# A change to a kernel

A Trainium2 kernel in raw Bass for eight cores. Each change is traced through the code before it is run; then its result is given, and at the end why.

## The inputs

From the reference program:

~~~python
D_MODEL = 1024
BATCH = 8
SEQ = 2048
DEPTH = 1
D_MIX = D_MODEL
N_DN_HEADS = 4
DN_HEAD_DIM = 128
D_DN = N_DN_HEADS * DN_HEAD_DIM
D_SC = D_MIX - D_DN
DN_CONV = 4
SC_CONV = 3
CHUNK = 64
D_FF = 4 * D_MODEL
EPS = 1e-6
D_IN = 4 * D_DN + 2 * N_DN_HEADS + 3 * D_SC
SPLIT_OFFSETS = (3 * D_DN, 4 * D_DN, 4 * D_DN + N_DN_HEADS, 4 * D_DN + 2 * N_DN_HEADS,
                 4 * D_DN + 2 * N_DN_HEADS + D_SC, 4 * D_DN + 2 * N_DN_HEADS + 2 * D_SC)
def setup_inputs(seed: int = 0) -> dict:
    key = jax.random.key(seed)
    ks = jax.random.split(key, 20)
    L, D = DEPTH, D_MODEL
    def nrm(k, shape, scale):
        return jax.random.normal(k, shape, jnp.float32) * scale
    def gain(k, shape):
        return 1.0 + 0.02 * jax.random.normal(k, shape, jnp.float32)
    dt = jnp.exp(jax.random.uniform(ks[9], (L, N_DN_HEADS), jnp.float32,
                                    float(np.log(1e-3)), float(np.log(1e-1))))
    return {
        "x": jax.random.normal(ks[0], (BATCH, SEQ, D), jnp.float32),
        "c": jax.random.normal(ks[1], (BATCH, D), jnp.float32),
        "w_ada": nrm(ks[2], (L, D, 6 * D), 0.5 * D ** -0.5),
        "b_ada": nrm(ks[3], (L, 6 * D), 0.01),
        "pre_mix_norm_w": gain(ks[4], (L, D)),
        "post_mix_norm_w": gain(ks[5], (L, D)),
        "w_in": nrm(ks[6], (L, D, D_IN), D ** -0.5),
        "dn_conv_w": nrm(ks[7], (L, DN_CONV, 3 * D_DN), DN_CONV ** -0.5),
        "dn_a_log": jnp.log(jax.random.uniform(ks[8], (L, N_DN_HEADS), jnp.float32, 1.0, 16.0)),
        "dn_dt_bias": dt + jnp.log(-jnp.expm1(-dt)),
        "dn_norm_w": gain(ks[10], (L, DN_HEAD_DIM)),
        "sc_conv_w": nrm(ks[11], (L, SC_CONV, D_SC), SC_CONV ** -0.5),
        "w_out": nrm(ks[12], (L, D_MIX, D), D_MIX ** -0.5),
        "pre_ffn_norm_w": gain(ks[13], (L, D)),
        "post_ffn_norm_w": gain(ks[14], (L, D)),
        "w_ff1": nrm(ks[15], (L, D, D_FF), D ** -0.5),
        "w_ff2": nrm(ks[16], (L, D_FF, D), D_FF ** -0.5),
    }
~~~

## The kernel

This version passes the check below. Parts that the changes do not touch are left out, as marked.

~~~python
import contextlib
import numpy as np
import ml_dtypes
import concourse.bass as bass
import concourse.mybir as mybir
from concourse.bass_utils import run_bass_kernel_spmd
F32 = mybir.dt.float32
BF16 = mybir.dt.bfloat16
ALU = mybir.AluOpType
AF = mybir.ActivationFunctionType
NCORES = 8
SEQ = 2048
D = 1024
DIN = 3592
NH = 4
DH = 128
DFF = 4096
EPS = 1e-6
NT = SEQ // 128
GT = 4
NGR = NT // GT
GTOK = GT * 128
NEG = -1e9
WIN_C0 = [0, 512, 1024, 1536, 2056, 2568, 3080]
WIN_Q, WIN_Z, WIN_B, WIN_C, WIN_H = 0, 3, 4, 5, 6
GATE_C0 = 2048
TB = 2
NG = NT // TB
NHS = 8
NBLK = NG * 4
NPRE = 4
NACC = 3
DN_STEPS = 25
def v4(ap):
    return ap.rearrange("p (h n) -> p h n", h=4)
def bc_inner(col4):
    return col4.unsqueeze(2).to_broadcast([128, 4, 128])
def bc_mid(m):
    return m.unsqueeze(1).to_broadcast([128, 4, 128])
class Ticks:
    def __init__(self):
        self.parts = [{}, {}, {}]
        self.now = 0
        self.small = set()
    def room(self, lag):
        while any(self.now + lag + d in self.small for d in (-1, 0, 1)):
            lag += 1
        self.small.add(self.now + lag)
        return lag
    def put(self, part, lag, step):
        self.parts[part].setdefault(self.now + lag, []).append(step)
    def listed(self):
        end = max(max(p) for p in self.parts if p) + 1
        return [s for n in range(end) for p in self.parts for s in p.get(n, [])]
def spread(items, a, b):
    return [(a + (b - a) * (i + 0.5) / len(items), it) for i, it in enumerate(items)]
def order_a():
    tk = Ticks()
    def half(kind, idx, part, second):
        tk.put(0, 0, (kind, idx, part, second))
        if not second:
            return
        if kind == "q":
            g, c = idx // 12, idx % 12
            tk.put(2, 0, ("q", idx, 0, 2))
            for j in range(3):
                tk.put(2, 1 + j, ("q", idx, 0, 3 + j))
            tk.put(2, 4, ("q", idx, 0, 6))
            tk.put(2, 5, ("q", idx, 0, 7))
            if c < 8 and c % 2 == 1:
                tk.put(2, 6, ("ssq", g * 4 + c // 2, 0, 0))
                tk.put(2, tk.room(7), ("ssq", g * 4 + c // 2, 0, 1))
            if c == 7:
                for k in range(3):
                    tk.put(2, 10 + k, ("gb", g, 0, k))
                lag = tk.room(13)
                for k in range(3):
                    tk.put(2, lag + k, ("gb", g, 0, 3 + k))
        elif kind == "z":
            tk.put(2, 0, ("z", idx, 0, 2))
            tk.put(2, 0, ("z", idx, 0, 3))
        elif kind == "sc":
            tk.put(2, 0, ("sc", idx, part, 2))
            if part == 1:
                for j in range(3):
                    tk.put(2, 1 + j, ("sc", idx, 1, 3 + j))
        elif kind == "op":
            tk.put(2, 0, ("op", idx, part, 2))
    def ln_group(g, at, gap):
        for p in range(2):
            t0 = g * GT + 2 * p
            base = at + p * 4 * gap
            for a in range(2):
                for k in range(3):
                    tk.put(2, base + a * gap + k, ("ln", t0 + a, 0, k))
            tk.put(2, base + 2 * gap + 2, ("ht", t0 // 2, 0, 0))
            tk.put(0, base + 2 * gap + 3, ("ht", t0 // 2, 0, 1))
    delta = sorted([(t * DN_STEPS / 2.0 + k, t, k) for t in range(NT) for k in range(DN_STEPS)])
    ln_group(0, 0, 3)
    tk.now += 22
    at, ready, cur = 0, [], None
    for r in range(NGR + 1):
        more = r < NGR
        units = []
        if more:
            tk.put(0, 0, ("gates", r, 0, 0))
            tk.small.add(tk.now)
            units += spread([("q", r * 12 + c, 0) for c in range(12)], 0, 0.85)
        if r > 0:
            ss = []
            for i in range(4 * r - 4, 4 * r):
                ss += [("sc", i, 0), ("sc", i, 1), ("z", i, 0), ("sc", i, 2)]
            units += spread(ss, 0, 0.9)
        units = [it for _, it in sorted(units)]
        if r + 1 < NGR:
            ln_group(r + 1, 2, 6 if r > 0 else 3)
        ada = [("ada", j, 0, 0) for j in range(4, 12)] if r == 1 else []
        side = [[("lnb", t, 0, k)] for t in range(TB) for k in range(7)] if not more else []
        if side:
            side.append([("lnb", t, 0, 7) for t in range(TB)] + [("h2", 0, 0, 0)])
        n_dn = 0 if r == 0 else len([d for d in delta if d[0] < r * 50 or not more])
        n_tick = 2 * (len(units) + (8 if r > 1 else 2))
        start, t0 = at, tk.now
        while units or cur or at < n_dn or ada or side or (ready and not more):
            n = tk.now - t0
            if cur:
                half(*cur, 1)
                cur = None
            else:
                late = any(u[0] == "sc" for u in units)
                due = [x for x in ready if x[0] <= tk.now and not (x[1][1] // GT == r - 1 and (late or n < 54))]
                if due and (not units or (n // 2) % 4 == 3):
                    cur = due[0][1]
                    ready.remove(due[0])
                elif units:
                    cur = units.pop(0)
                if cur:
                    half(*cur, 0)
            if ada and n % 4 == 2:
                tk.put(2, tk.room(0), ada.pop(0))
            if side and n >= 6 and not (units and side[0][0][1] > 0):
                for step in side.pop(0):
                    tk.put(2, 0, step)
            want = 2 * (n + 1) if not more else (n + 1) * (n_dn - start) // n_tick
            left = 2
            while at < n_dn and at - start < want and left > 0:
                _, t, k = delta[at]
                tk.put(1, 0, ("dn", t, 0, k))
                at += 1
                left -= 1
                if k == DN_STEPS - 1:
                    ready += [(tk.now + 3, ("op", t, nh)) for nh in range(2)]
            tk.now += 1
        if r == 0:
            tk.now += 8
    return tk.listed()
def order_b():
    out = []
    side_ln = [[("lnb", t, 0, k) for t in range(g * TB, g * TB + TB) for k in range(8)] + [("h2", g, 0, 0)] for g in range(NG)]
    out += [("ff1", 0, p, 0) for p in range(NHS // 2)]
    for b in range(NBLK):
        g = b // 4
        if b + 1 < NBLK:
            out += [("ff1", b + 1, p, 0) for p in range(NHS // 2)]
        for u in range(4):
            out.append(("ff2", b, u, 0))
            if b % 4 == 3 and u % 2 == 1:
                out += [("epi", g, u // 2, k) for k in range(5)]
            elif b % 4 < 3 and g + 1 < NG and not (b % 4 == 0 and u < 2):
                out += side_ln[g + 1][:2]
                side_ln[g + 1] = side_ln[g + 1][2:]
    assert not any(side_ln[1:])
    return out
OA = order_a()
OB = order_b()
RING = {}
for _s in OA:
    if (_s[0] in ("q", "z", "sc", "op") and _s[3] == 0) or _s[0] in ("gates", "ada") or (_s[0] == "ssq" and _s[3] == 1) or (_s[0] == "gb" and _s[3] == 3):
        RING[_s[:3]] = 4 + len(RING)
RING_USER = {n: key for key, n in RING.items()}
RING_DONE = {}
for _s in OA:
    if _s[:3] in RING and not (_s[0] in ("q", "z", "sc", "op") and _s[3] != 1) and not (_s[0] == "ssq" and _s[3] != 1) and not (_s[0] == "gb" and _s[3] != 3):
        RING_DONE[_s[:3]] = 5 + len(RING_DONE)
assert len(RING_DONE) == len(RING)
PRE_USE = {}
for _s in OA:
    if (_s[0] in ("q", "z") and _s[3] == 2) or (_s[0] == "sc" and _s[2:] == (0, 2)):
        PRE_USE[_s[:2]] = len(PRE_USE)
PRE_USER = {n: key for key, n in PRE_USE.items()}
ACC_USE = {}
for _s in OA:
    if (_s[0] == "q" and _s[3] == 2) or (_s[0] == "sc" and _s[2:] == (1, 3)):
        ACC_USE[_s[:2]] = len(ACC_USE)
ACC_USER = {n: key for key, n in ACC_USE.items()}
T0_USE = [(_s[0], _s[1]) for _s in OA if (_s[0] == "ht" and _s[3] == 0) or (_s[0] == "dn" and _s[3] == 24) or (_s[0] == "lnb" and _s[3] == 7 and _s[1] % 2 == 0)]
T1_USE = [(_s[0], _s[1]) for _s in OA if (_s[0] == "ht" and _s[3] == 0) or (_s[0] == "dn" and _s[3] == 2) or (_s[0] == "lnb" and _s[3] == 7 and _s[1] % 2 == 0)]
SM_AT = {}
for _s in OA:
    if _s[0] == "gates" or (_s[0] == "ssq" and _s[3] == 1) or (_s[0] == "gb" and _s[3] == 3):
        SM_AT[_s[:2]] = len(SM_AT) + 1
PE_MARKS = ["gr", "tr", "mk", "kk", "qk", "x0"]
for _k in range(1, 7):
    PE_MARKS += ["y%d" % _k] + (["x%d" % _k] if _k < 6 else []) + ["w%d" % _k]
PE_MARKS += ["s1", "pr", "o", "s3", "tro"]
ACT_MARKS = ["egr", "DT", "X0"]
for _k in range(1, 7):
    ACT_MARKS += (["X%d" % _k] if _k < 6 else []) + ["W%d" % _k]
ACT_MARKS += ["vn", "sq", "Sb", "oc"]
DVE_MARKS = ["vk", "qke", "BT", "att", "W0"] + ["Y%d" % _k for _k in range(1, 7)] + ["r", "S", "ov", "on", "onz"]
POOL_MARKS = ["grep", "dg", "pw"]
PE_AT = {m: i + 1 for i, m in enumerate(PE_MARKS)}
ACT_AT = {m: i + 1 for i, m in enumerate(ACT_MARKS)}
DVE_AT = {m: i + 1 for i, m in enumerate(DVE_MARKS)}
POOL_AT = {m: i + 1 for i, m in enumerate(POOL_MARKS)}
PD_FILLS = ["gr", "kk", "qk", "x0"]
for _k in range(1, 7):
    PD_FILLS += ["y%d" % _k] + (["x%d" % _k] if _k < 6 else []) + ["w%d" % _k]
PD_FILLS += ["s1", "pr", "o", "s3"]
PD_FREED = {"gr": ("act", "DT"), "kk": ("dve", "BT"), "qk": ("dve", "att"), "x0": ("act", "X0"),
            "s1": ("dve", "r"), "pr": ("act", "vn"), "o": ("dve", "on"), "s3": ("dve", "S")}
for _k in range(1, 7):
    PD_FREED.update({"y%d" % _k: ("dve", "Y%d" % _k), "x%d" % _k: ("act", "X%d" % _k), "w%d" % _k: ("act", "W%d" % _k)})
PD_NO = {m: i for i, m in enumerate(PD_FILLS)}
FF_AT = [next(s for s in OA if s[0] == "dn" and s[1:] == (15, 0, 0)), [s for s in OA if s[0] == "sc" and s[2:] == (2, 2)][-1]]
def build_program():
    nc = bass.Bass("TRN2", target_bir_lowering=False)
    def din(name, shape, dt=F32):
        return nc.dram_tensor(name, list(shape), dt, kind="ExternalInput").ap()
    x_d = din("x", [SEQ, D])
    ccol_d = din("ccol", [128, 8])
    wada_d = din("w_ada", [D, 6 * D]).rearrange("(kc p) n -> p kc n", p=128)
    badac_d = din("b_ada_col", [128, 6, 8])
    bada_d = din("b_ada", [6 * D])
    wprec_d = din("w_pre_col", [128, 8])
    wpreffnc_d = din("w_preffn_col", [128, 8])
    wpost_d = din("w_post", [D])
    wpostffn_d = din("w_postffn", [D])
    win_d = din("w_in", [D, DIN]).rearrange("(kc p) n -> p kc n", p=128)
    cw_d = din("dn_conv_col", [128, 12, 4])
    alog_d = din("dn_a_log", [NH])
    dtb_d = din("dn_dt_bias", [NH])
    nw_d = din("dn_norm_w", [DH]).rearrange("(p o) -> p o", o=1)
    scw_d = din("sc_conv_col", [128, 4, 3])
    wout_d = din("w_out", [D, D]).rearrange("(kc p) n -> p kc n", p=128)
    wff1_d = din("w_ff1", [D, DFF]).rearrange("(kc p) n -> p kc n", p=128)
    wff2_d = din("w_ff2", [DFF, D]).rearrange("(fc p) n -> p fc n", p=128)
    identb_d = din("ident_bf", [128, 128], BF16)
    tri_d = din("tri", [128, 128])
    masks_d = din("masks", [128, 8, 128], BF16)
    out_d = nc.dram_tensor("out", [SEQ, D], F32, kind="ExternalOutput").ap()
    st = contextlib.ExitStack()
    with st:
        TOTAL = 212736
        arena_t = st.enter_context(nc.sbuf_tensor("arena", [128, TOTAL // 2], BF16))
        class Arena:
            def __init__(self, base, size):
                self.base, self.size, self.cur = base, size, 0
            def alloc(self, nbytes, dt=BF16):
                nbytes = (nbytes + 15) // 16 * 16
                assert self.cur + nbytes <= self.size, (self.cur, nbytes, self.size)
                off = self.base + self.cur
                self.cur += nbytes
                ap = arena_t[:, off // 2:(off + nbytes) // 2]
                return ap.bitcast(F32) if dt == F32 else ap
        P_SZ, R1_SZ, R3_SZ, A_SZ = 16 * 1024, 64 * 1024, 34 * 1024, 64 * 1024
        BS_SZ = TOTAL - (P_SZ + R1_SZ + R3_SZ + A_SZ)
        R1_BASE, R3_BASE, A_BASE, BS_BASE = P_SZ, P_SZ + R1_SZ, P_SZ + R1_SZ + R3_SZ, P_SZ + R1_SZ + R3_SZ + A_SZ
        AP_ = Arena(0, P_SZ)
        R1 = arena_t[:, R1_BASE // 2:R3_BASE // 2]
        R3 = arena_t[:, R3_BASE // 2:A_BASE // 2]
        RA = arena_t[:, A_BASE // 2:BS_BASE // 2]
        WIN_BYTES = 8 * DIN * 2
        A1t = Arena(R1_BASE + WIN_BYTES, R1_SZ - WIN_BYTES)
        AA = Arena(A_BASE, A_SZ)
        ABw = Arena(BS_BASE, 16 * 1024)
        ABt = Arena(BS_BASE + 16 * 1024, 12 * 1024)
        ABs = Arena(BS_BASE + 28 * 1024, BS_SZ - 28 * 1024)
        pbanks = [st.enter_context(nc.psum_tensor("pb%d" % i, [128, 512], F32)) for i in range(6)]
        pbanks = [t[:, :] for t in pbanks]
        ptbs = [st.enter_context(nc.psum_tensor("ptb%d" % i, [128, 1024], BF16)) for i in range(2)]
        ptbs = [t[:, :] for t in ptbs]
        PD = [pbanks[2:4], pbanks[4:6]]
        ident = AP_.alloc(256)
        early = AP_.alloc(2048, F32)
        tri, onesf = early[:, 0:128], early[:, 128:256]
        Sbf = early.bitcast(BF16)[:, 512:1024]
        masks_r = AP_.alloc(2048)
        masks = masks_r.rearrange("p (k n) -> p k n", k=8)
        Gm = AP_.alloc(4096, F32)
        Gf = AP_.alloc(4096, F32)
        crep_r = AP_.alloc(2048)
        crep = crep_r.rearrange("p (k m) -> p k m", k=8)
        junk0 = crep_r[:, 0:512]
        onesb = AP_.alloc(256)
        smallc = AP_.alloc(64 * 4, F32)
        negA, dtb, alog = smallc[:, 0:4], smallc[:, 4:8], smallc[:, 8:12]
        ccol, cact = smallc[:, 16:24], smallc[:, 24:32]
        sgn8, bias8, coef8 = smallc[:, 32:40], smallc[:, 40:48], smallc[:, 48:56]
        nhalf = smallc[:, 56:60]
        nwc = smallc[:, 60:61]
        cwt = AP_.alloc(12 * 4 * 4, F32).rearrange("p (c j) -> p c j", c=12)
        scwt = AP_.alloc(4 * 3 * 4, F32).rearrange("p (c j) -> p c j", c=4)
        modc = AP_.alloc(4 * 8 * 4, F32).rearrange("p (v k) -> p v k", v=4)
        badac = AP_.alloc(6 * 8 * 4, F32).rearrange("p (v k) -> p v k", v=6)
        wnc = AP_.alloc(2 * 8 * 4, F32).rearrange("p (v k) -> p v k", v=2)
        cactb = AP_.alloc(16)
        ysq = AP_.alloc(128, F32)
        win_s = [R1[:, i * 4096:(i + 1) * 4096].rearrange("p (k n) -> p k n", k=8) for i in range(7)]
        wgate_s = R1[:, 7 * 4096:7 * 4096 + 64].rearrange("p (k n) -> p k n", k=8)
        wout_s = ABw.alloc(16 * 1024).rearrange("p (k n) -> p k n", k=8)
        bst = Arena(BS_BASE, 2048).alloc(2048, F32)
        wst = [R3[:, i * 4096:(i + 1) * 4096].rearrange("p (k n) -> p k n", k=8) for i in range(4)]
        o17 = R3.rearrange("p (k n) -> p k n", k=8)
        ocatT = o17[:, :, 128:128 + SEQ]
        yT = o17[:, :, 0:SEQ]
        qkvT = [AA.alloc(12 * GTOK * 2).rearrange("p (c n) -> p c n", c=12)]
        hT3 = AA.alloc(8 * GTOK * 2).rearrange("p (k n) -> p k n", k=8)
        hTs = [ocatT[:, :, (g + 1) * GTOK:(g + 2) * GTOK] for g in range(NGR - 1)] + [hT3]
        wst2 = hT3
        PREB = (GTOK + 3) * 4
        PRE = [AA.alloc(PREB, F32) for _ in range(2)]
        ACC = [AA.alloc(GTOK * 4, F32) for _ in range(2)]
        qkvT.append(AA.alloc(12 * GTOK * 2).rearrange("p (c n) -> p c n", c=12))
        Sst = AA.alloc(2048, F32)
        XN = [ABt.alloc(2048) for _ in range(2)]
        xin = ABt.alloc(4096, F32)
        PRE.append(ABt.alloc(PREB, F32))
        PRE.append(A1t.alloc(PREB, F32))
        ACC.append(A1t.alloc(GTOK * 4, F32))
        SQ_r = A1t.alloc(2 * GTOK * 2)
        SQ = SQ_r.rearrange("p (c n) -> p c n", c=2)
        gx, ax, ss = A1t.alloc(128, F32), A1t.alloc(128, F32), A1t.alloc(128, F32)
        Lk, GG = A1t.alloc(64, F32), A1t.alloc(128, F32)
        class Group:
            def __init__(self):
                self.gl, self.vks = ABs.alloc(128, F32), ABs.alloc(128, F32)
                self.bd, self.egl, self.qeps = ABs.alloc(64, F32), ABs.alloc(64, F32), ABs.alloc(64, F32)
        GRP = [Group(), Group()]
        halo = ABs.alloc(12 * 3 * 4, F32).rearrange("p (c j) -> p c j", c=12)
        halo2 = ABs.alloc(4 * 2 * 4, F32).rearrange("p (c j) -> p c j", c=4)
        SCOL = [ABs.alloc(16, F32) for _ in range(4)]
        class Set:
            def __init__(self, ar, ay):
                self.grep = ar.alloc(2048, F32)
                gb = self.grep.bitcast(BF16)
                self.vn, self.X = gb[:, 0:512], gb[:, 512:1024]
                self.egr = self.r = ar.alloc(1024)
                self.DT = self.W = ar.alloc(1024)
# ... lines 350 to 357 left out
        DNS = [Set(AA, AA), Set(AA, A1t)]
# ... lines 359 to 361 left out
        XB = [None, None, AB2.alloc(4096, F32), AB2.alloc(4096, F32)]
        hidT = [AB2.alloc(NHS * TB * 128 * 2).rearrange("p (k n) -> p k n", k=NHS) for _ in range(2)]
        XB[0], XB[1] = AB2.alloc(4096, F32), AB2.alloc(4096, F32)
        RT = [AB2.alloc(2048, F32) for _ in range(2)]
        BCL = [ABs.alloc(16, F32) for _ in range(2)]
        BCE = [ABs.alloc(16, F32) for _ in range(2)]
        XN2 = [SQ_r, ACC[2].bitcast(BF16), early.bitcast(BF16)]
        ETM = [crep_r.bitcast(F32), masks_r.bitcast(F32)]
        def xn2_of(t):
            return XN2[min(t, 2)]
        def sem(name):
            return st.enter_context(nc.semaphore(name))
# ... lines 374 to 433 left out
        ADA_POS = {0: 1, 1: 0, 3: 3, 4: 2}
        ADA_INC = {0: 1, 1: 2, 2: 2, 3: 1, 4: 2, 5: 2}
        ada_after = np.cumsum([ADA_INC[j // 2] for j in range(12)]).tolist()
        BST_USE = {j: i for i, j in enumerate([4, 5, 10, 11])}
        GBP, GBA = 11, 6
        def ring_done(kind, idx, part):
            return RING_DONE[(kind, idx, part)]
        def ring_bank(kind, idx, part):
            return pbanks[RING[(kind, idx, part)] % 2]
        def pre_of(kind, idx):
            return PRE[PRE_USE[(kind, idx)] % NPRE]
        def acc_of(kind, idx):
            return ACC[ACC_USE[(kind, idx)] % NACC]
        def mark(sems, table, size, t, m):
            return sems[t % 2], t // 2 * size + table[m]
        def pe_mark(t, m):
            return mark(d_pe, PE_AT, len(PE_MARKS), t, m)
        def act_mark(t, m):
            return mark(d_act, ACT_AT, len(ACT_MARKS), t, m)
        def dve_mark(t, m):
            return mark(d_dve, DVE_AT, len(DVE_MARKS), t, m)
        def pool_mark(t, m):
            return mark(d_pool, POOL_AT, len(POOL_MARKS), t, m)
        def set_bank(t, m):
            return PD[t % 2][(t // 2 * len(PD_FILLS) + PD_NO[m]) % 2]
        def heads():
            return [slice(h * 128, (h + 1) * 128) for h in range(NH)]
# ... lines 461 to 473 left out
        def acc_free(eng, kind, idx):
            n = ACC_USE[(kind, idx)]
            if n < NACC:
                return
            was, j = ACC_USER[n - NACC]
            if was == "q":
                eng.wait_ge(qk_dve, j + 1)
            else:
                eng.wait_ge(sc_dve, j + 1)
        def old_group(eng, g, m):
            if g >= 2:
                for t in (4 * (g - 2) + 2, 4 * (g - 2) + 3):
                    eng.wait_ge(*dve_mark(t, m))
        def pe_program(pe):
            def fill(kind, idx, part):
# ... lines 489 to 499 left out
                elif was == "op":
                    pe.wait_ge(yo_dve, 2 * j + at + 1)
                elif was == "ada":
                    pe.wait_ge(ada_dve, ada_after[j])
                else:
                    pe.wait_ge(sm_act, SM_AT[(was, j)])
                return pbanks[n % 2]
            def ada(j, ps):
                stg = wst[j] if j < 4 else wst2
                if j < 4:
# ... lines 510 to 521 left out
            def t_free(uses, n, act_side):
                if n == 0:
                    return
                was, j = uses[n - 1]
                if was == "ht":
                    pe.wait_ge(hT_act if act_side else hT_dve, 4 * (j + 1))
                elif was == "dn":
                    pe.wait_ge(*(act_mark(j, "oc") if act_side else dve_mark(j, "vk")))
                else:
                    pe.wait_ge(h2_act if act_side else h2_dve, 4)
            def lnb(t):
                pe.wait_ge(lb_act, 2 * t + 2)
                if t >= 2:
                    pe.wait_ge(h2_act, 4 * (t // 2))
                    pe.wait_ge(h2_dve, 4 * (t // 2))
                elif t == 0:
                    t_free(T0_USE, T0_USE.index(("lnb", 0)), True)
                    t_free(T1_USE, T1_USE.index(("lnb", 0)), False)
                for kc in range(8):
                    at = (kc % 4) * 256 + t % 2 * 128
                    i = pe.transpose(ptbs[kc // 4][:, at:at + 128], xn2_of(t)[:, kc * 128:(kc + 1) * 128], ident)
                i.then_inc(lb_pe, 1)
            pe.wait_ge(cact_dve, 13)
            pe.wait_ge(const_in[0], 16)
            for j in range(4):
                if j >= 2:
                    pe.wait_ge(ada_dve, ada_after[j - 2])
                ada(j, pbanks[j % 2])
            for kind, idx, part, step in OA:
                if kind == "ht" and step == 0:
                    pe.wait_ge(ln_act, 4 * idx + 4)
                    t_free(T0_USE, T0_USE.index(("ht", idx)), True)
                    t_free(T1_USE, T1_USE.index(("ht", idx)), False)
                    for a in range(2):
                        for kc in range(8):
# ... lines 557 to 559 left out
                elif kind == "gates":
# ... lines 561 to 564 left out
                    ps = fill(kind, idx, part)
                    for t in range(GT):
                        for kc in range(8):
                            i = pe.matmul(ps[:, t * 8:t * 8 + 8], lhsT=hTs[idx][:, kc, t * 128:(t + 1) * 128], rhs=wgate_s[:, kc, :], start=(kc == 0), stop=(kc == 7))
                    i.then_inc(ring_pe, 1)
                elif kind in ("q", "z", "sc") and step < 2:
                    if kind == "q":
                        g, c, sl = idx // 12, idx % 4, idx % 12 // 4
                    elif kind == "z":
                        g, c, sl = idx // GT, idx % GT, WIN_Z
                    else:
                        g, c, sl = idx // 4, idx % 4, (WIN_C, WIN_H, WIN_B)[part]
# ... lines 577 to 587 left out
                elif kind == "op" and step < 2:
                    if step == 0:
                        if idx == 0:
                            pe.wait_ge(wout_rdy, 2)
                        pe.wait_ge(*act_mark(idx, "oc"))
                        pe.wait_ge(sc_dve, 4 * (idx // GT + 1))
                        fill(kind, idx, part)
                    ps = ring_bank(kind, idx, part)
                    for kc in range(4 * step, 4 * step + 4):
                        i = pe.matmul(ps, lhsT=ocatT[:, kc, idx * 128:(idx + 1) * 128], rhs=wout_s[:, kc, part * 512:(part + 1) * 512], start=(kc == 0), stop=(kc == 7))
                    if step == 1:
                        i.then_inc(ring_pe, 1)
                elif kind == "ssq" and step == 1:
                    pe.wait_ge(sq_dve, idx + 1)
                    ps = fill(kind, idx, part)
                    for j in range(2):
                        for t in range(GT):
                            i = pe.matmul(ps[:, j * 4 + t:j * 4 + t + 1], lhsT=SQ[:, j, t * 128:(t + 1) * 128], rhs=onesb[:, 0:1])
                    i.then_inc(ring_pe, 1)
                elif kind == "gb" and step == 3:
                    pe.wait_ge(gb_pool, GBP * idx + 7)
                    ps = fill(kind, idx, part)
                    g4 = GRP[idx % 2].gl.rearrange("p (t c) -> p t c", t=4)[:, :, 0:4]
                    pe.matmul(ps[:, 0:16], lhsT=tri, rhs=g4)
                    pe.matmul(ps[:, 16:32], lhsT=onesf, rhs=g4).then_inc(ring_pe, 1)
                elif kind == "ada":
                    ada(idx, fill(kind, idx, part))
                elif kind == "lnb" and step == 7:
                    lnb(idx)
                elif kind == "dn":
                    t, g = idx, idx // GT
                    B, inc = DNS[t % 2], d_pe[t % 2]
                    qkv = qkvT[g % 2]
                    cols = slice(t % GT * 128, (t % GT + 1) * 128)
                    def bank(m):
                        n = t // 2 * len(PD_FILLS) + PD_NO[m]
                        if n >= 2:
                            r0, was = divmod(n - 2, len(PD_FILLS))
                            eng, at = PD_FREED[PD_FILLS[was]]
                            pe.wait_ge(*(act_mark if eng == "act" else dve_mark)(2 * r0 + t % 2, at))
                        elif t < 2:
                            pe.wait_ge(ada_dve, ada_after[3])
                        return set_bank(t, m)
# ... lines 631 to 636 left out
                    elif step == 2:
                        pe.wait_ge(qk_dve, 12 * (g + 1))
                        t_free(T1_USE, T1_USE.index(("dn", t)), False)
                        for c in range(8):
                            i = pe.transpose(ptbs[1][:, c * 128:(c + 1) * 128], qkv[:, 4 + c, cols], ident)
# ... lines 642 to 714 left out
                    elif step == 24:
                        pe.wait_ge(*dve_mark(t, "onz"))
                        t_free(T0_USE, T0_USE.index(("dn", t)), True)
                        for hs in heads():
                            i = pe.transpose(ptbs[0][:, hs], B.on[:, hs], ident)
# ... lines 720 to 762 left out
        def act_program(act):
# ... lines 764 to 767 left out
            def lnb(t, k):
                xb, xn2 = XB[t % 4], xn2_of(t)
                bc = BCL[t % 2]
                if k == 4:
                    act.wait_ge(lb_dve, 5 * t + 5)
                    act.activation(out=xn2, in_=xb, func=AF.Square, accum_out=bc[:, 2:3]).then_inc(lb_act, 1)
                elif k == 6:
                    act.wait_ge(lb_pool, 4 * t + 4)
                    act.activation(out=xn2, in_=xb, func=AF.Identity, scale=bc[:, 3:4]).then_inc(lb_act, 1)
            def h2(g):
                act.wait_ge(lb_pe, TB * (g + 1))
                for kc in range(4):
                    act.activation(out=yT[:, kc, g * 256:(g + 1) * 256], in_=ptbs[0][:, kc * 256:(kc + 1) * 256], func=AF.Identity,
                                   bias=modc[:, 3, kc:kc + 1], scale=modc[:, 2, kc:kc + 1]).then_inc(h2_act, 1)
            for kind, idx, part, step in OA:
                if kind == "ln":
                    sc, xn = SCOL[idx % 4], XN[idx % 2]
                    if step == 0:
# ... lines 786 to 789 left out
                    elif step == 2:
                        act.wait_ge(ln_pool, 2 * idx + 2)
                        act.activation(out=xn, in_=xin, func=AF.Identity, scale=sc[:, 1:2]).then_inc(ln_act, 1)
                elif kind == "ht" and step == 1:
                    g = idx // 2
                    act.wait_ge(ht_pe, idx + 1)
# ... lines 796 to 807 left out
                elif kind == "q":
# ... lines 809 to 818 left out
                    elif step == 6:
                        act.wait_ge(conv2, idx + 1)
                        act.activation(out=pre[:, 0:GTOK], in_=acc, func=AF.Tanh).then_inc(tanh_act, 1)
                elif kind == "ssq" and step == 1:
                    b = idx % 4
                    act.wait_ge(ring_pe, ring_done(kind, idx, part))
# ... lines 825 to 827 left out
                elif kind == "gb":
                    G = GRP[idx % 2]
                    if step == 1:
# ... lines 831 to 833 left out
                        act.activation(out=ax, in_=ax, func=AF.Ln, bias=1.0).then_inc(gb_act, 1)
                        act.wait_ge(sm_act, SM_AT[("ssq", 4 * idx + 3)])
                        act.activation(out=Lk.rearrange("p (t h) -> p t h", t=4), in_=ss[:, 16:32].rearrange("p (h t) -> p t h", t=4), func=AF.Ln, bias=EPS).then_inc(gb_act, 1)
                        act.wait_ge(gb_act, GBA * idx + 3)
# ... lines 838 to 870 left out
                elif kind == "h2":
                    h2(idx)
                elif kind == "dn":
                    t, g = idx, idx // GT
                    B, G, inc = DNS[t % 2], GRP[g % 2], d_act[t % 2]
                    if step == 1:
                        act.wait_ge(*pe_mark(t, "gr"))
                        act.activation(out=B.egr, in_=set_bank(t, "gr"), func=AF.Exp).then_inc(inc, 1)
                    elif step == 3:
                        act.wait_ge(*pe_mark(t, "mk"))
                        act.wait_ge(gb_pool, GBP * g + 10)
                        for h, hs in enumerate(heads()):
                            c = t % GT * 4 + h
                            i = act.activation(out=B.DT[:, hs], in_=set_bank(t, "gr")[:, hs], func=AF.Exp, bias=G.bd[:, c:c + 1])
                        i.then_inc(inc, 1)
# ... lines 886 to 929 left out
        def dve_program(dve):
            dve.memset(onesb, 1.0).then_inc(ones_set, 1)
            dve.memset(onesf, 1.0).then_inc(ones_set, 1)
            dve.wait_ge(cact_act, 1)
            dve.tensor_scalar(out=negA, in0=negA, scalar1=-1.0, scalar2=None, op0=ALU.mult).then_inc(cact_dve, 1)
            dve.wait_ge(cact_act, 2)
            dve.tensor_scalar(out=cact, in0=cact, scalar1=1.0, scalar2=None, op0=ALU.add).then_inc(cact_dve, 1)
            dve.wait_ge(cact_dve, 2)
            dve.reciprocal(out=cact, in_=cact).then_inc(cact_dve, 1)
# ... lines 939 to 943 left out
            for kc in range(8):
                dve.tensor_scalar(out=crep[:, kc, :], in0=onesb, scalar1=cact[:, kc:kc + 1], scalar2=None, op0=ALU.mult).then_inc(cact_dve, 1)
            dve.wait_ge(const_in[7], 16)
            dve.tensor_scalar(out=cwt, in0=cwt, scalar1=0.5, scalar2=None, op0=ALU.mult).then_inc(cact_dve, 1)
            def ada(j, ps):
                vec, half = j // 2, j % 2
                had = ada_after[j] - ADA_INC[vec]
                dve.wait_ge(ring_pe, j + 1 if j < 4 else ring_done("ada", j, 0))
                if vec in (2, 5):
                    Gs = (Gm if vec == 2 else Gf)[:, half * 512:(half + 1) * 512]
                    u = BST_USE[j]
                    dve.wait_ge(bst_in[0], 16 * (u + 1))
# ... lines 956 to 959 left out
                else:
                    ci = ADA_POS[vec]
                    if j == 0:
                        for i in (9, 10, 11):
                            dve.wait_ge(const_in[i], 16)
                    dst = modc[:, ci, half * 4:(half + 1) * 4]
                    dve.tensor_tensor(out=dst, in0=ps[:, 0:4], in1=badac[:, vec, half * 4:(half + 1) * 4], op=ALU.add).then_inc(ada_dve, 1)
                    if vec in (1, 4):
                        wn = wnc[:, 0 if vec == 1 else 1, half * 4:(half + 1) * 4]
                        dve.wait_ge(ada_dve, had + 1)
                        dve.scalar_tensor_tensor(out=dst, in0=dst, scalar=1.0, in1=wn, op0=ALU.add, op1=ALU.mult).then_inc(ada_dve, 1)
# ... lines 971 to 994 left out
            def h2(g):
                dve.wait_ge(lb_pe, TB * (g + 1))
                for kc in range(4, 8):
                    dve.tensor_scalar(out=yT[:, kc, g * 256:(g + 1) * 256], in0=ptbs[1][:, (kc - 4) * 256:(kc - 3) * 256],
                                      scalar1=modc[:, 2, kc:kc + 1], scalar2=modc[:, 3, kc:kc + 1], op0=ALU.mult, op1=ALU.add).then_inc(h2_dve, 1)
            for j in range(4):
                ada(j, pbanks[j % 2])
            for kind, idx, part, step in OA:
                if kind == "ht" and step == 1:
                    g = idx // 2
                    dve.wait_ge(ht_pe, idx + 1)
# ... lines 1006 to 1012 left out
                elif kind == "q":
# ... lines 1014 to 1026 left out
                    elif step == 7:
# ... lines 1028 to 1032 left out
                        dve.scalar_tensor_tensor(out=qkvT[g % 2][:, c, :], in0=pre[:, 0:GTOK], scalar=1.0, in1=acc, op0=ALU.add, op1=ALU.mult).then_inc(qk_dve, 1)
                elif kind == "ssq" and step == 0:
                    g, b = idx // 4, idx % 4
                    dve.wait_ge(qk_dve, g * 12 + 2 * b + 2)
                    if idx >= 1:
                        dve.wait_ge(ring_pe, ring_done("ssq", idx - 1, 0))
                    qq = qkvT[g % 2][:, 2 * b:2 * b + 2, :]
                    dve.tensor_tensor(out=SQ, in0=qq, in1=qq, op=ALU.mult).then_inc(sq_dve, 1)
# ... lines 1041 to 1051 left out
                            dve.tensor_tensor(out=pre[:, 3:3 + GTOK], in0=ring_bank("sc", idx, 1), in1=pre[:, 3:3 + GTOK], op=ALU.mult).then_inc(sc_ch, 1)
# ... lines 1053 to 1064 left out
                        dve.tensor_tensor(out=ocatT[:, 4 + c, g * GTOK:(g + 1) * GTOK], in0=ring_bank("sc", idx, 2), in1=acc_of("sc", idx), op=ALU.mult).then_inc(sc_dve, 1)
                elif kind == "op":
# ... lines 1067 to 1071 left out
                    elif step == 2:
                        u = 2 * idx + part
                        dve.wait_ge(yo_act, u + 1)
                        dve.tensor_copy(out=yT[:, part * 4:(part + 1) * 4, idx * 128:(idx + 1) * 128], in_=v4(ring_bank("op", idx, part))).then_inc(yo_dve, 1)
                elif kind == "ada":
                    ada(idx, ring_bank("ada", idx, 0))
                elif kind == "lnb":
                    lnb(idx, step)
                elif kind == "h2":
                    h2(idx)
                elif kind == "dn":
                    t, g = idx, idx // GT
                    B, G, inc = DNS[t % 2], GRP[g % 2], d_dve[t % 2]
                    qkv = qkvT[g % 2]
                    cols = slice(t % GT * 128, (t % GT + 1) * 128)
                    if step == 2:
                        dve.wait_ge(*pe_mark(t, "tr"))
                        dve.wait_ge(gb_act, GBA * (g + 1))
                        dve.tensor_tensor(out=B.vk.rearrange("p (c n) -> p c n", c=8), in0=ptbs[1].rearrange("p (c n) -> p c n", c=8),
                                          in1=G.vks[:, t % GT * 8:t % GT * 8 + 8].unsqueeze(2).to_broadcast([128, 8, 128]), op=ALU.mult).then_inc(inc, 1)
                    elif step == 3:
                        dve.wait_ge(*act_mark(t, "egr"))
# ... lines 1094 to 1117 left out
                    elif step == 21:
# ... lines 1119 to 1124 left out
                        for h, hs in enumerate(heads()):
                            c = t % GT * 4 + h
                            i = dve.scalar_tensor_tensor(out=Sst[:, hs], in0=Sst[:, hs], scalar=G.egl[:, c:c + 1], in1=set_bank(t, "s3")[:, hs], op0=ALU.mult, op1=ALU.add)
                        i.then_inc(inc, 1)
                    elif step == 22:
                        dve.wait_ge(*act_mark(t, "sq"))
                        dve.wait_ge(gb_pool, GBP * (g + 1))
                        dve.scalar_tensor_tensor(out=B.oc[:, 4:8], in0=B.oc[:, 0:4], scalar=1.0 / DH, in1=G.qeps[:, t % GT * 4:t % GT * 4 + 4], op0=ALU.mult, op1=ALU.add).then_inc(inc, 1)
                    elif step == 23:
                        dve.wait_ge(*pool_mark(t, "pw"))
# ... lines 1135 to 1167 left out
        def pool_program(pool):
# ... lines 1169 to 1189 left out
            def root(out, in_, scale, shift, done, before):
                pool.tensor_scalar(out=out, in0=in_, scalar1=scale, scalar2=shift, op0=ALU.mult, op1=ALU.add).then_inc(done, 1)
                pool.wait_ge(done, before + 1)
                pool.tensor_tensor(out=out, in0=out, in1=nhalf[:, 0:1], op=ALU.pow).then_inc(done, 1)
            def lnb(t, k):
                bc = BCL[t % 2]
                if k == 1:
                    pool.wait_ge(lb_dve, 5 * t + 1)
                    root(bc[:, 1:2], bc[:, 0:1], 1.0 / D, EPS, lb_pool, 4 * t)
                elif k == 5:
                    pool.wait_ge(lb_act, 2 * t + 1)
                    root(bc[:, 3:4], bc[:, 2:3], 1.0 / D, EPS, lb_pool, 4 * t + 2)
            def load_ff1(i):
                pool.dma_start(out=ff1_s[i], in_=wff1_d[:, :, i * 512:(i + 1) * 512]).then_inc(ff1_in[i], 16)
            def load_ff2(i):
                pool.dma_start(out=ff2_s[:, i * 4:(i + 1) * 4, :], in_=wff2_d[:, i * 4:(i + 1) * 4, :]).then_inc(ff2_in[i], 16)
            for kind, idx, part, step in OA:
                if kind == "ln" and step == 1:
                    sc = SCOL[idx % 4]
                    pool.wait_ge(ln_act, 2 * idx + 1)
# ... lines 1210 to 1225 left out
                    pool.tensor_copy(out=pre_of("sc", idx)[:, 1:3], in_=halo2[:, c, :]).then_inc(pre2_head, 1)
# ... lines 1227 to 1229 left out
                    pool.tensor_copy(out=halo2[:, idx % 4, :], in_=pre_of("sc", idx)[:, GTOK + 1:GTOK + 3]).then_inc(halo2_saved, 1)
                elif kind == "gb":
                    G = GRP[idx % 2]
# ... lines 1233 to 1235 left out
                    if step == 0:
# ... lines 1237 to 1244 left out
                        pool.wait_ge(gb_pool, g0 + 3)
                        pool.tensor_scalar(out=gx, in0=gx, scalar1=0.0, scalar2=None, op0=ALU.max).then_inc(gb_pool, 1)
                        pool.wait_ge(gb_pool, g0 + 4)
                        pool.tensor_tensor(out=ax, in0=ax, in1=gx, op=ALU.add).then_inc(gb_pool, 1)
                    elif step == 2:
# ... lines 1250 to 1254 left out
                        pool.tensor_tensor(out=s8, in0=s8, in1=coef8.unsqueeze(1).to_broadcast(th), op=ALU.mult).then_inc(gb_pool, 1)
                        pool.wait_ge(sm_act, SM_AT[("ssq", 4 * idx + 3)])
                        pool.tensor_scalar(out=G.qeps.rearrange("p (t h) -> p t h", t=4), in0=ss[:, 0:16].rearrange("p (h t) -> p t h", t=4),
                                           scalar1=EPS * DH, scalar2=EPS * EPS * DH, op0=ALU.mult, op1=ALU.add).then_inc(gb_pool, 1)
# ... lines 1259 to 1261 left out
                    elif step == 4:
                        pool.wait_ge(sm_act, SM_AT[("gb", idx)])
                        pool.wait_ge(gb_pool, g0 + 9)
                        pool.tensor_tensor(out=G.bd, in0=G.bd, in1=GG[:, 0:16], op=ALU.subtract).then_inc(gb_pool, 1)
                        pool.wait_ge(gb_pool, g0 + 10)
                        pool.tensor_tensor(out=Lk, in0=G.bd, in1=GG[:, 16:32], op=ALU.add).then_inc(gb_pool, 1)
                elif kind == "ada":
                    if idx < 11:
                        pool.wait_ge(ring_pe, ring_done("ada", idx, 0))
                        pool.dma_start(out=wst2, in_=wada_d[:, :, (idx + 1) * 512:(idx + 2) * 512]).then_inc(wst2_in, 16)
                    else:
# ... lines 1273 to 1275 left out
                elif kind == "lnb":
                    lnb(idx, step)
                elif kind == "dn":
                    t, g = idx, idx // GT
                    B, G, inc = DNS[t % 2], GRP[g % 2], d_pool[t % 2]
                    if step == 0:
                        pool.wait_ge(gb_pool, GBP * g + 7)
                        if t >= 2:
                            pool.wait_ge(*pe_mark(t - 2, "s3"))
                        pool.tensor_copy(out=v4(B.grep), in_=bc_inner(G.gl[:, t % GT * 8:t % GT * 8 + 4])).then_inc(inc, 1)
                    elif step == 4:
                        pool.wait_ge(*dve_mark(t, "BT"))
                        pool.affine_select(out=v4(B.BT), in_=v4(B.BT), pattern=[[0, 4], [1, 128]], compare_op=ALU.not_equal, fill=-1.0, base=0, channel_multiplier=-1).then_inc(inc, 1)
                    elif step == 22:
                        pool.wait_ge(*dve_mark(t, "ov"))
# ... lines 1291 to 1321 left out
        def sp_program(sp):
# ... lines 1323 to 1326 left out
            def load_b(j):
                vec, half = j // 2, j % 2
                cols = slice(half * 512, (half + 1) * 512)
                sp.dma_start(out=(Gm if vec == 2 else Gf)[:, cols], in_=bada_d[j * 512:(j + 1) * 512].partition_broadcast(128)).then_inc(bst_in[0], 16)
                sp.dma_start(out=bst, in_=(wpost_d if vec == 2 else wpostffn_d)[cols].partition_broadcast(128)).then_inc(bst_in[1], 16)
            for kind, idx, part, step in OA:
                if kind == "ln" and step == 0:
                    if idx >= 1:
                        sp.wait_ge(ln_act, 2 * idx)
                    sp.dma_start(out=xin, in_=x_d[idx * 128:(idx + 1) * 128, :]).then_inc(xin_in, 16)
                    if idx == 3:
                        load_b(4)
                elif kind == "ada" and idx in (4, 5, 10):
                    sp.wait_ge(ada_dve, ada_after[idx])
                    load_b({4: 5, 5: 10, 10: 11}[idx])
# ... lines 1342 to 1362 left out
def _consts():
    i = np.arange(128)
    ident = np.eye(128, dtype=np.float32).astype(ml_dtypes.bfloat16)
    tri = (i[:, None] <= i[None, :]).astype(np.float32)
    m = np.zeros((128, 8, 128), np.float32)
    for k in range(7):
        s = 1 << k
        same = (i[:, None] // (2 * s)) == (i[None, :] // (2 * s))
        low = same & ((i[:, None] % (2 * s)) >= s) & ((i[None, :] % (2 * s)) < s)
        lv = -(low | (i[:, None] == i[None, :])).astype(np.float32)
        m[:, k, :] = lv.T if k == 0 else lv
    m[:, 7, :] = np.where(i[None, :] >= i[:, None], 0.0, NEG)
    return dict(ident_bf=ident, tri=tri, masks=m.astype(ml_dtypes.bfloat16))
def make_in_maps(x, c, w_ada, b_ada, pre_mix_norm_w, post_mix_norm_w, w_in, dn_conv_w, dn_a_log, dn_dt_bias,
# ... lines 1377 to 1399 left out
def kernel(**inputs):
    nc = build_program()
    in_maps = make_in_maps(**inputs)
    res = run_bass_kernel_spmd(nc, in_maps, core_ids=list(range(NCORES)))
    return np.stack([np.asarray(r["out"], dtype=np.float32) for r in res.results], axis=0)
~~~

## The check

Each version is built for the chip and then run in the instruction-level simulator with its race detector on. The run must end, and the outputs must be finite and agree with the reference within bounds. A version can fail by a data race, a semaphore race, a deadlock, NaN or inf, wrong values, a read of memory that it has not written, or a refusal by the build. The simulator fills memory that was never written with NaN and refuses most reads of bytes that still belong to an earlier tile. The race detector takes semaphore waits and drains, with what follows from them, as order. Queue order serves between TensorE's matmuls and transposes, except in the row-tile case below; on another engine it does not order a compute instruction's write after an earlier compute instruction's read, whatever the distance. It also counts as data races, when nothing orders them, two engines on one PSUM bank and 32-partition quadrant, reads included; two matmuls from different row tiles of one tiling mode into one bank and quadrant; and two Pool instructions in which different Q7 cores both read or both write the same 16 partitions, the cores being counted from each operand's start partition. A wait on an engine's compute instruction covers its earlier compute instructions. Most reads of SBUF or PSUM bytes last written under another tensor's name are refused, padding included.

## Change 1, to the kernel above

~~~diff
--- before.py
+++ after.py
@@ -119,7 +119,7 @@
         if side:
             side.append([("lnb", t, 0, 7) for t in range(TB)] + [("h2", 0, 0, 0)])
         n_dn = 0 if r == 0 else len([d for d in delta if d[0] < r * 50 or not more])
-        n_tick = 2 * (len(units) + (8 if r > 1 else 2))
+        n_tick = len(units) + (8 if r > 1 else 2)
         start, t0 = at, tk.now
         while units or cur or at < n_dn or ada or side or (ready and not more):
             n = tk.now - t0
@@ -128,21 +128,23 @@
                 cur = None
             else:
                 late = any(u[0] == "sc" for u in units)
-                due = [x for x in ready if x[0] <= tk.now and not (x[1][1] // GT == r - 1 and (late or n < 54))]
-                if due and (not units or (n // 2) % 4 == 3):
+                due = [x for x in ready if x[0] <= tk.now and not (x[1][1] // GT == r - 1 and (late or n < 27))]
+                if due and (not units or n % 4 == 3):
                     cur = due[0][1]
                     ready.remove(due[0])
                 elif units:
                     cur = units.pop(0)
                 if cur:
                     half(*cur, 0)
-            if ada and n % 4 == 2:
+                    half(*cur, 1)
+                    cur = None
+            if ada and n % 2 == 1:
                 tk.put(2, tk.room(0), ada.pop(0))
             if side and n >= 6 and not (units and side[0][0][1] > 0):
                 for step in side.pop(0):
                     tk.put(2, 0, step)
-            want = 2 * (n + 1) if not more else (n + 1) * (n_dn - start) // n_tick
-            left = 2
+            want = 4 * (n + 1) if not more else (n + 1) * (n_dn - start) // n_tick
+            left = 4
             while at < n_dn and at - start < want and left > 0:
                 _, t, k = delta[at]
                 tk.put(1, 0, ("dn", t, 0, k))
~~~

### Trace

1. The hunks, in the diff's order.
   - `n_tick` is halved: it is the pace at which `dn` steps are released per tick. It touches the merge order of `dn` with everything else.
   - `n < 54` becomes `n < 27`, and `(n // 2) % 4 == 3` becomes `n % 4 == 3`: where `op` units are inserted.
   - `half(*cur, 1)` and `cur = None` now follow `half(*cur, 0)` in the same tick: each projection unit takes one tick instead of two. It touches the two ring banks `pbanks[0:2]`, and the spacing of PRE, ACC, SQ and their semaphores.
   - `ada` goes out at `n % 2 == 1` instead of `n % 4 == 2`.
   - `want` is 4 per tick in the last round and `left` is 4: up to four `dn` steps per tick.
   No operand, shape, buffer or semaphore is new. Only the list OA changes, and with it the tables built from it.

2. How OA is used. `listed()` emits tick by tick, and within a tick part 0, then 1, then 2, each in the order of `put`. All the engine programs that walk `OA` do so in that same order. A wait whose increment stands earlier in OA can be met. A wait that needs a later step of its own engine cannot. The Trainium skill's page on PSUM says that the ScalarE and VectorE queues are strict FIFO, so a blocked wait holds everything behind it. The lags in `half` (1 to 7 ticks) were left as they are while units now come twice as fast.

3. Ring banks. A unit at tick T has its two halves in part 0. The `q` drain is `tk.put(2, 0, ("q", idx, 0, 2))`, so it stands in part 2 of T. The next fill is in part 0 of T+1 and waits for ring use n-2. `q`, `z`, `sc` and `op` drain at lag 0, so they stand before that fill. `RING_DONE` counts step 1 of these units, and the halves of one unit are adjacent. For the ring itself the suspicion closes as far as printed; `fill` is partly left out.

4. ACC slots in round 0. Is `NACC = 3` enough at one `q` per tick? Round 0 has 12 `q` units and nothing else: `ready` is empty, and `ss` units need `r > 0`. Let t be `tk.now` at the start. Under the new loop `("q", i, 0)` runs at tick t+i:
   - step 2 (slot taken) at t+i;
   - steps 3, 4, 5 at t+i+1, +2, +3;
   - step 6 (tanh) at t+i+4;
   - step 7 (the product that ends the use) at t+i+5.
   `ACC_USE` counts `_s[0] == "q" and _s[3] == 2`, so q0, q1, q2 take slots 0, 1, 2 and q3 takes slot 0 again. `acc_free` for q3 has n = 3, `ACC_USER[0]` is ("q", 0), and it executes `eng.wait_ge(qk_dve, j + 1)`, that is `qk_dve >= 1`. The first increment of `qk_dve` is q0's step 7, `dve.scalar_tensor_tensor(... in0=pre[:, 0:GTOK] ... in1=acc ...).then_inc(qk_dve, 1)`, at tick t+5. Step 2 of q3 stands at t+3, two ticks before it.

5. Was the order different before? In the old loop a unit took two ticks: q0's second half at t+1 and q3's at t+7. Step 7 of q0 stood at t+6 and step 2 of q3 at t+7. The wait then pointed backwards; now it points forwards.

6. Does a forward wait really block? The body of `q` step 2 is left out, so the waiting engine is not printed. Each case is followed.
   - ScalarE waits at q3's step 2 (tick t+3). Step 7 of q0 multiplies with `pre[:, 0:GTOK]`, which holds the tanh written by `act.activation(out=pre[:, 0:GTOK], in_=acc, func=AF.Tanh).then_inc(tanh_act, 1)` at q0's step 6, tick t+4. That is behind the blocked wait on ScalarE. VectorE cannot have a valid step 7 without it, so `qk_dve` stays 0.
   - VectorE waits at q3's step 2. Its own step 7 of q0 comes two ticks later in its stream. It waits for itself.
   - If the first ACC write came only at step 3, q3's wait would be at t+4. Step 7 of q0 is at t+5, still later. On VectorE it is the same self-wait. On ScalarE, t+4 holds both q0's step 6 and q3's step 3, and q0's was put first, so that variant alone might go on.
   GpSimd cannot read PSUM, as the Trainium skill's PSUM page states, so it does not drain the projection bank.

7. PRE slots give a second count. `NPRE = 4`, and `PRE_USE` also counts `q` step 2. q4 takes slot 0 of q0 at tick t+4, while q0's step 7, the last printed reader of that `pre`, stands at t+5. PRE is filled at the drain of a PSUM bank, so its writer is ScalarE or VectorE. On VectorE a wait for `qk_dve` would be a self-wait. `pre_free` is left out, so whether its wait names `qk_dve` is not settled. On ScalarE q0's tanh at t+4 was put before q4's step 2, so this wait alone could be met. The ACC count of step 4 is the stronger one.

8. Short convolution in the last round. `sc` part 1 has taps at lags 1, 2, 3, and part 2 step 2 multiplies by `acc_of("sc", idx)`. Round 4 has only `sc` and `z` units, with an `op` at n = 3, 7, 11, 15 and 19 among them. By hand: (14, part 0) at n = 10, `op` at 11, (14, part 1) at 12, `z` at 13, (14, part 2) at 14. Its step 2 stands at tick 14, while the third tap stands at tick 15. In the old loop part 2's drain came at least four ticks after part 1's second half, behind the tap. The tap's engine is left out; if it is VectorE, the product waits for its own later tap, a second cycle. It is met long after step 4.

9. The `dn` pace. `delta` keeps its sorted order and `dn` steps go into part 1 in that order, so the order among them is unchanged. `left = 4` alters only where they fall between units, and `n_dn` is unchanged. `ready` still puts `op` three ticks after `k == DN_STEPS - 1`. The `ada` units still pass through `tk.room`, which keeps their ticks apart from the other small ring uses. Nothing here is met before round 0's fourth `q`.

10. Weighing. The first fault is the ACC wait of q3 in round 0: `qk_dve >= 1` is needed at tick t+3, and its only source is q0's step 7 at t+5, which needs a tanh at t+4. On ScalarE this is a cycle with VectorE; on VectorE it is a wait for itself. It depends on list order, not on timing, so it holds on every schedule. A wait is present, so the result is a stop rather than a race or wrong values. The forecast is that the engines stop in the first group of `q` units. The remaining doubt is the unprinted place of the `acc_free` call.

Verdict before the run: it deadlocks (chance of passing: 3 in 100).

### Result

The version deadlocked.

~~~text
DeadlockException: Deadlock detected!
simulate(): machine quiescent with 5 timeline(s) still parked — deadlock:
  Core 0: DVE waits for ACT, ACT waits for DVE.
  Core 0: DVE is stuck at I-10833 (EventSemaphore, just before kernel.py:1028): tap_act (Sem146) is 3 and must be >= 4. ACT I-8708 (Activation, kernel.py:820) would add 1, but comes 1 instruction after I-8707, where ACT is stuck; 44 more instructions would add to it.
  Core 0: ACT is stuck at I-8707 (EventSemaphore, just before kernel.py:820): qk_dve (Sem152) is 0 and must be >= 1. DVE I-10838 (TensorScalarPtr, kernel.py:1035) would add 1, but comes 5 instructions after I-10833, where DVE is stuck; 47 more instructions would add to it.
  Core 0: PL is stuck at I-13249 (EventSemaphore, just before kernel.py:1219): qk_dve (Sem152) is 0 and must be >= 1. DVE I-10838 (TensorScalarPtr, kernel.py:1035) would add 1, but comes 5 instructions after I-10833, where DVE is stuck; 47 more instructions would add to it.
  Core 0: SP is stuck at I-14208 (EventSemaphore, just before kernel.py:1338): ln_act (Sem138) is 9 and must be >= 10. ACT I-8710 (Activation, kernel.py:794) would add 1, but comes 3 instructions after I-8707, where ACT is stuck; 22 more instructions would add to it.
  Core 0: PE is stuck at I-301 (EventSemaphore, just before kernel.py:587): tap_act (Sem146) is 3 and must be >= 4. ACT I-8708 (Activation, kernel.py:820) would add 1, but comes 1 instruction after I-8707, where ACT is stuck; 44 more instructions would add to it.
~~~

## Trying a fix

Step 4, in step 6's ScalarE case: ACT I-8707 needs qk_dve at 1, while DVE at I-10833 needs tap_act at 4. A repair must halve every tick distance: the q, ssq, gb and sc lags, the ln gaps (ht otherwise lands after gates), and room's margin, which ada saturates.

~~~diff
--- before.py
+++ after.py
@@ -44,5 +44,5 @@
         self.small = set()
     def room(self, lag):
-        while any(self.now + lag + d in self.small for d in (-1, 0, 1)):
+        while self.now + lag in self.small:
             lag += 1
         self.small.add(self.now + lag)
@@ -65,14 +65,14 @@
             tk.put(2, 0, ("q", idx, 0, 2))
             for j in range(3):
-                tk.put(2, 1 + j, ("q", idx, 0, 3 + j))
-            tk.put(2, 4, ("q", idx, 0, 6))
-            tk.put(2, 5, ("q", idx, 0, 7))
+                tk.put(2, 1 + j // 2, ("q", idx, 0, 3 + j))
+            tk.put(2, 2, ("q", idx, 0, 6))
+            tk.put(2, 3, ("q", idx, 0, 7))
             if c < 8 and c % 2 == 1:
-                tk.put(2, 6, ("ssq", g * 4 + c // 2, 0, 0))
-                tk.put(2, tk.room(7), ("ssq", g * 4 + c // 2, 0, 1))
+                tk.put(2, 3, ("ssq", g * 4 + c // 2, 0, 0))
+                tk.put(2, tk.room(4), ("ssq", g * 4 + c // 2, 0, 1))
             if c == 7:
                 for k in range(3):
-                    tk.put(2, 10 + k, ("gb", g, 0, k))
-                lag = tk.room(13)
+                    tk.put(2, 5 + k, ("gb", g, 0, k))
+                lag = tk.room(7)
                 for k in range(3):
                     tk.put(2, lag + k, ("gb", g, 0, 3 + k))
@@ -84,5 +84,5 @@
             if part == 1:
                 for j in range(3):
-                    tk.put(2, 1 + j, ("sc", idx, 1, 3 + j))
+                    tk.put(2, 1 + j // 2, ("sc", idx, 1, 3 + j))
         elif kind == "op":
             tk.put(2, 0, ("op", idx, part, 2))
@@ -114,5 +114,5 @@
         units = [it for _, it in sorted(units)]
         if r + 1 < NGR:
-            ln_group(r + 1, 2, 6 if r > 0 else 3)
+            ln_group(r + 1, 2, 3 if r > 0 else 2)
         ada = [("ada", j, 0, 0) for j in range(4, 12)] if r == 1 else []
         side = [[("lnb", t, 0, k)] for t in range(TB) for k in range(7)] if not more else []
~~~

Step 7 of q0 now stands in tick t+3, put before step 2 of q3, so the ACC wait points backwards; the third sc tap precedes its product. Group 1's last ht falls at tick 17, before gates at 20. Small ring uses may now stand in neighbouring ticks, never in one, so each fill still finds its bank drained. The left-out waits on PRE, halos and the last round's lnb are the risk; a pass is likelier than not. Chance of passing: 77 in 100.

The patched version passed the check.

The passing run confirms the shortened schedule in simulation; the patched version was not run on a chip. The patch cures the fault and keeps each hunk of the change, giving up ticks of slack. "Must halve every tick distance" is false: the pad `tk.now += 8` stays, and round 0's ln gap goes from 3 to 2. A pad of 12 would also put ht before gates. No run tested the ln or `room` hunk alone.

## Why change 1 failed

`OA` fixes each engine's order, and the ScalarE and VectorE queues are strict FIFO, so a wait must not need, directly or through another engine, a step of its own engine listed behind it. Two ticks per unit protected these lines: q0's release stood at t+6, q3's take at t+7. A chip would be harmed: the Trainium skill's page on debugging hangs names unsatisfiable semaphore waits as a cause of hangs (not run on a chip).

The trace in hindsight. The forecast was right, by the right cause. Step 4 decided it, and of step 6's cases the ScalarE one is real; the message closes it through `tap_act`, ahead of the tanh the trace used.

Step 7 is false in "so its writer is ScalarE or VectorE": printed Pool code copies into `pre_of("sc", idx)[:, 1:3]`, and Pool itself is stuck on `qk_dve` >= 1, likely the slot wait for q4.

Step 2 gives the lags in `half` as 1 to 7 ticks; the `gb` steps put there stand at lags of 10 and more. That changes nothing for q3's wait, but a repair has to count them.

The place of the `acc_free` call, named as a doubt, is settled as to the engine: the message puts the wait on ACT. That this is q3's step 2 is likely, since it stands right before the activation that raises `tap_act` to 4.

Step 8's second cycle recounts correctly (tap at 15, product at 14), but its engine is unprinted and it was not run. In the patched version the third tap has lag 2 and was put first, so it precedes the product in tick 14.

The trace did not follow `ln_group`, whose ticks the change left alone. Group 1's last `ht` would stand at tick 23 of round 0, while the next `gates` stands at 20. No run showed this one.

To carry over. When a generated schedule issues units faster but keeps fixed lags and slot counts, recount each slot's reuse against its last use: with 3 slots, a release 5 ticks after the take needs units at least 2 ticks apart here. Recount the fixed tick distances elsewhere in the schedule as well.
